# A change to a kernel

A Trainium2 kernel in raw Bass. Each change is traced through the code before it is run; then its result is given, and at the end why.

## The inputs

From the reference program:

~~~python
D_MODEL = 2048
BATCH = 1
SEQ = 256
DEPTH = 1
DEC_BATCH = 8
DEC_SEQ = 8
PAST_LEN = 1024
PAGE_SIZE = 128
N_HEADS = 16
HEAD_DIM = 64
KV_HEADS = 4
NSA_WIDTH = N_HEADS * HEAD_DIM
KV_WIDTH = KV_HEADS * HEAD_DIM
ROT_DIM = HEAD_DIM // 4
ROPE_THETA = 500000.0
L_CMP = 32
STRIDE = 16
CMP_R = L_CMP // STRIDE
CMP_HIDDEN = 128
L_SEL = 64
SEL_RATIO = L_SEL // STRIDE
SEL_INNER = (L_SEL - L_CMP) // STRIDE + 1
TOP_N = 16
WINDOW = 512
WIN_QB = 128
SEL_QB = 32
SGU_WIDTH = D_MODEL // 2
SGU_GROUPS = 8
SGU_GROUP_DIM = SGU_WIDTH // SGU_GROUPS
CHUNK = 128
MIX_WIDTH = NSA_WIDTH + SGU_WIDTH
IN_COLS = NSA_WIDTH + 6 * KV_WIDTH + 3 * N_HEADS + 2 * SGU_WIDTH
N_MEM = 256
MEM_HEADS = 4
MEM_HEAD_DIM = 128
MEM_WIDTH = MEM_HEADS * MEM_HEAD_DIM
N_GROUPS = 4
EXPERTS_PER_GROUP = 4
N_EXPERTS = N_GROUPS * EXPERTS_PER_GROUP
TOP_K_IN_GROUP = 2
EXPERT_FF = 512
EPS = 1e-6
NEG_INF = -1e30
BIG = 1e9
kernel_name = 'nsa_gmlp_hybrid_step'
~~~

The reference program's inputs, by name, type and shape:

~~~text
x_prompt: float32 [1, 256, 2048]
x_sample: float32 [8, 8, 2048]
cache_cmp_k: float32 [1, 80, 128, 4, 64]
cache_cmp_v: float32 [1, 80, 128, 4, 64]
cache_sel_k: float32 [1, 80, 128, 4, 64]
cache_sel_v: float32 [1, 80, 128, 4, 64]
cache_win_k: float32 [1, 8, 512, 4, 64]
cache_win_v: float32 [1, 8, 512, 4, 64]
cache_mem_k: float32 [1, 8, 256, 4, 128]
cache_mem_v: float32 [1, 8, 256, 4, 128]
page_table: int32 [8, 8]
mem_prompt: float32 [1, 256, 2048]
w_in: float32 [1, 2048, 4656]
g_attn_norm: float32 [1, 2048]
pe_cmp_k: float32 [1, 32, 64]
w_cmp_k1: float32 [1, 2048, 128]
w_cmp_k2: float32 [1, 128, 64]
pe_cmp_v: float32 [1, 32, 64]
w_cmp_v1: float32 [1, 2048, 128]
w_cmp_v2: float32 [1, 128, 64]
g_sgu_v: float32 [1, 1024]
w_sgu: float32 [1, 8, 128, 128]
b_sgu: float32 [1, 8, 128]
g_nsa_out: float32 [1, 1024]
g_sgu_out: float32 [1, 1024]
w_out: float32 [1, 2048, 2048]
g_mem_norm: float32 [1, 2048]
g_mem_src: float32 [1, 2048]
w_mem_q: float32 [1, 2048, 512]
w_mem_k: float32 [1, 2048, 512]
w_mem_v: float32 [1, 2048, 512]
w_mem_o: float32 [1, 512, 2048]
g_moe_norm: float32 [1, 2048]
w_router_group: float32 [1, 2048, 4]
w_router_expert: float32 [1, 2048, 16]
w_exp_gate: float32 [1, 16, 2048, 512]
w_exp_up: float32 [1, 16, 2048, 512]
w_exp_down: float32 [1, 16, 512, 2048]
g_final: float32 [2048]
~~~

## The kernel

This version passes the check below. Parts that the changes do not touch are left out, as marked.

~~~python
from contextlib import ExitStack, contextmanager
import concourse.bass as bass
import numpy as np
from concourse import mybir
F32 = mybir.dt.float32
I32 = mybir.dt.int32
ALU = mybir.AluOpType
ACT = mybir.ActivationFunctionType
AX = mybir.AxisListType.X
D = 2048
P = 128
KC = D // P
SEQ = 256
NB = 8
NT = 8
NS = NB * NT
# ... lines 17 to 20 left out
HD = 64
NG = 4
NJ = NH // NG
KVW = NG * HD
# ... lines 25 to 30 left out
NCP = NSUBP - 1
STRIDE_ROWS = PAGE // STRIDE
LSEL = 64
NBLK = PAST // LSEL
WIN = 512
SW = 1024
# ... lines 37 to 43 left out
NE = 16
# ... lines 45 to 48 left out
SCALE = HD ** -0.5
# ... lines 50 to 53 left out
TILES = 3
TOK = SEQ + NS
TURNS_MAX = NE + 2 * (SEQ + NS) // NS
# ... lines 57 to 59 left out
    rows = np.zeros((TILES, P))
    rows[0], rows[1] = p, P + p
    rows[2] = PAST + p % NT
# ... lines 63 to 91 left out
        "tile_over": np.tile(np.array([-1.0, NS, 2 * NS, 3 * NS, 4 * NS]), (P, 1)),
        "before": np.tile((np.arange(NE)[None, :] < np.arange(NE)[:, None]).reshape(1, -1) * 1.0, (P, 1)),
        "turn_no": np.tile(np.arange(TURNS_MAX + 2) * 1.0, (P, 1)),
        "pair_no": np.tile(np.arange(TURNS_MAX // 2) * 2.0, (P, 1)),
        "slot_no": np.tile(np.arange(P) % NS * 1.0, (P, 1)),
# ... lines 97 to 111 left out
        self.sem, self.n, self.turn, self.eng = sem, 0, 0, None
    def on(self, eng):
        self.eng = eng
        return self
    def link(self, ins):
        self.n += 1
        ins.then_inc(self.sem, 1)
        self.eng.wait_ge(self.sem, self.turn + self.n)
    @contextmanager
    def loop(self, i, turns, per):
        start, self.turn = self.n, i * per
        yield
        assert self.n - start == per, self.n - start
        self.n, self.turn = start + turns * per, 0
def trunk(nc, A, out, scratch, const_at):
    top = ExitStack()
    with top:
        def sb(scope, name, shape, dt=F32):
            return scope.enter_context(nc.sbuf_tensor(name, shape, dt))
        kept_sems, phase_sems = [], []
        def sem(name, keep=False):
            handle = nc.alloc_semaphore(name=name)
            (kept_sems if keep else phase_sems).append(handle)
            return handle
# ... lines 136 to 139 left out
        bank2 = [top.enter_context(nc.psum_tensor(f"bank2_{i}", [P, 1024], F32)) for i in range(4)]
        bank = [bank2[i // 2][:, 512 * (i % 2):512 * (i % 2) + 512] for i in range(8)]
# ... lines 142 to 145 left out
        def cst(name, **dims):
            a, n = const_at[name]
            v = const[:, a:a + n]
            return v.rearrange(dims.pop("to"), **dims) if dims else v
# ... lines 150 to 159 left out
        window_out = sem("window_out", True)
# ... lines 161 to 173 left out
        right = lambda name, shape: w1_scope.enter_context(nc.sbuf_tensor(name, shape, F32, side="right"))
# ... lines 175 to 179 left out
        hT = in_scope.enter_context(nc.sbuf_tensor("hT", [P, KC, TOK], F32, side="right"))
        wbuf = [raw[:, :, :].rearrange("p u (c n) -> p (u c) n", n=512),
                in_scope.enter_context(nc.sbuf_tensor("w_in1", [P, KC * IN_WIDE], F32, side="right"))]
# ... lines 183 to 190 left out
        with ExitStack() as scope:
# ... lines 192 to 205 left out
            NORMS = [(mem_x[:, r, :], P, mem_loaded[r], gain_src, hmT[:, :, r * P:(r + 1) * P], hn[:, r, :]) for r in range(2)] \
# ... lines 207 to 234 left out
                def _(act):
                    for k, (src, rows, loaded, _, _, to) in enumerate(NORMS):
                        act.wait_ge(loaded, 16)
                        if k >= 3:
                            act.wait_ge(turned, 4 * (k - 2))
                        act.activation(to, src, ACT.Square, accum_out=ms[0:rows, k:k + 1]).then_inc(squared, 1)
                        act.wait_ge(scaled, k + 1)
                        act.activation(ms[0:rows, k:k + 1], ms[0:rows, k:k + 1], ACT.Sqrt).then_inc(rooted, 1)
                    for k in range(4):
                        act.wait_ge(mem_made, k + 1)
                        act.copy(mem_kv[:, k % 2, MW * (k // 2):MW * (k // 2) + MW], bank[4 * (k // 2) + k % 2]).then_inc(mem_kept, 1)
# ... lines 246 to 432 left out
                def _(pool):
                    pool.memset(QQ[NS:P, 2, :], 0.0).then_inc(blank_q, 1)
                    pool.memset(Z[NS:P, 2, :], 0.0).then_inc(blank_q, 1)
                    pool.wait_ge(ready, made(NT_IN - 1, P3))
                    pool.wait_ge(w_summed, added(NT_IN - 1, T4))
                    for turn in range(2):
                        gather_cmp(pool, turn)
# ... lines 440 to 723 left out
                def _(sp):
                    sp.dma_start(const[:, P:GAP_END], A["const"][:, P:GAP_END]).then_inc(pages_loaded, 16)
                    sp.dma_start(pages[:, :], A["page_table"].rearrange("b n -> (b n)").unsqueeze(0)).then_inc(pages_loaded, 16)
                    sp.wait_ge(gates_stored, 16)
                    for h in range(NH):
                        sp.dma_start(gates_ht[h * NT:(h + 1) * NT, :, :],
                                     scratch["gates"][:, 3 * h:3 * h + 3].rearrange("(b t) c -> t b c", b=NB)).then_inc(gates_loaded, 16)
                    for u in range(2):
                        src = out[("cmp_k_p", "cmp_v_p")[u]][0, 0].rearrange("(n s) g d -> n (s g d)", s=STRIDE)
                        for v in range(2):
                            sp.wait_ge(regrouped[v], NB + u - 1)
                        sp.dma_start(raw[0:NSUBP, u, :], src).then_inc(prompt_loaded[u], 16)
                    sp.wait_ge(gates_loaded, 16 * NH)
                    sp.wait_ge(pages_loaded, 32)
                    first_pages.extend(ids_of(sp, 0))
                @block.gpsimd
                def _(pool):
                    for u in range(2):
                        pool.tensor_tensor(w_both[:, u, :, :], w1[:, u, 0:8, :], w1[:, u, 8:16, :], ALU.add).then_inc(w_summed, 1)
                    pool.memset(q_bd[:, :, :, :], 0.0)
                    pool.memset(qr_bd[:, :, :, :], 0.0).then_inc(bd_zero, 1)
                    for turn in range(2, NB):
                        for v in range(2):
                            pool.wait_ge(regrouped[v], turn - 1)
                        gather_cmp(pool, turn)
# ... lines 749 to 831 left out
                    def activate(turn):
                        heads, nk = heads_of(turn)
                        act.wait_ge(hid_added, turn + 1)
                        act.activation(hid[:, 0:heads * nk], hid[:, 0:heads * nk], ACT.Silu,
                                       bias=pe_bias[:, turn % 2:turn % 2 + 1]).then_inc(hid_ready, 1)
# ... lines 837 to 1082 left out
                    def step(b, u, i, left):
                        for n, blocks in enumerate(PBLOCKS):
                            act.wait_ge(p_turned, b * 4 + n + 1)
                            full = [k for k, x in enumerate(blocks) if x[2] == P]
                            part = [k for k, x in enumerate(blocks) if x[2] < P]
                            for k in part:
                                act.copy(pT[0:NS, blocks[k][0], :], bank[6 + n % 2][0:NS, k * P:k * P + P])
                            a, z, slot = full[0], full[-1] + 1, blocks[full[0]][0]
                            act.copy(pT[:, slot:slot + z - a, :], bank[6 + n % 2][:, a * P:z * P].rearrange("p (k r) -> p k r", r=P)).then_inc(p_copied, 1)
                        if left > 1:
                            copy_keys(act, act.copy, 0, b + 2, range(4))
                        if left:
                            exps(b + 1, 1 - u)
                        if left > 1:
                            copy_keys(act, act.copy, 0, b + 2, range(4, 6))
                        if left:
                            act.wait_ge(o_made[u], i + 1)
                            values(b + 1)
# ... lines 1101 to 1164 left out
                    def step(b, u, i, left):
                        if left:
                            take(b + 1, 1 - u)
                            if left > 1:
                                queries(b + 2)
                                copy_keys(dve, dve.tensor_copy, 1, b + 2)
                            normalise(b + 1, 1 - u)
                        dve.wait_ge(o_made[u], i + 1)
                        for g in range(NG):
                            rows = slice(32 * g, 32 * g + 32)
                            ins = dve.tensor_copy(o_s[rows, b, :],
                                                  bank[3][rows, 256 + HD * (g % 2):256 + HD * (g % 2) + HD])
                        ins.then_inc(o_kept, 1)
                        if left:
                            compressed(b + 1)
# ... lines 1180 to 1183 left out
        mix = mix_scope.enter_context(nc.sbuf_tensor("mix", [P, TILES, D], F32, side="right"))
        with ExitStack() as scope:
# ... lines 1186 to 1219 left out
            with nc.Block() as block:
                @block.sync
                def _(sp):
                    sp.dma_start(w_s, A["w_sgu"][0].rearrange("g t s -> t g s")).then_inc(ws_loaded, 16)
                    sp.dma_start(b_s[:, :], A["b_sgu"][0]).then_inc(ws_loaded, 16)
                    for b in range(NB):
                        sp.dma_start(scratch["moe_y"][b * NT:b * NT + NT, 0:SW].rearrange("t (h d) -> h t d", d=HD), o_s[:, b, :]).then_inc(o_stored, 16)
                    sp.wait_ge(o_stored, 16 * NB)
                    sp.dma_start(mix[0:NS, 2, 0:SW], scratch["moe_y"][0:NS, 0:SW]).then_inc(o_placed, 16)
                    sp.wait_ge(o_placed, 16)
# ... lines 1230 to 1344 left out
                def _(act):
                    def exps(n):
                        r, c, j = STEPS[n]
                        act.wait_ge(s_taken, n + 1)
                        for y in range(4):
                            v = maps[n % 4][:, y, 0:(r + 1) * P]
                            ins = act.activation(v, v, ACT.Exp, scale=-1.0, bias=stat[:, n % 4, 0, y:y + 1], accum_out=stat[:, n % 4, 1, y:y + 1])
# ... lines 1352 to 1388 left out
                def _(dve):
                    own = dve_steps.on(dve)
                    def take(n):
# ... lines 1392 to 1397 left out
                        for y in range(4):
                            ins = dve.tensor_tensor_reduce(out=maps[n % 4][:, y, 0:keys], in0=bank2[u][:, :].rearrange("p (y k) -> p y k", y=4)[:, y, 0:keys],
                                                           in1=causal, scale=-SCALE, scalar=HUGE, op0=ALU.add, op1=ALU.min,
                                                           accum_out=stat[:, n % 4, 0, y:y + 1])
                        ins.then_inc(s_taken, 1)
# ... lines 1403 to 1411 left out
                    def compressed():
                        wide = lambda v: v.unsqueeze(3).to_broadcast([P, 2, 16, NCP])
                        dve.wait_ge(c_scored, 1)
                        for r in range(2):
                            ins = dve.scalar_tensor_tensor(out=s_c[:, r, :, :], in0=bank[4][:, 240 * r:240 * r + 240].rearrange("p (h k) -> p h k", h=16), scalar=SCALE,
# ... lines 1417 to 1420 left out
                        dve.tensor_tensor(s_c[:, :, :, :], s_c[:, :, :, :], wide(stat_c[:, 0]), ALU.subtract).then_inc(c_centred, 1)
                    def compressed_weights():
# ... lines 1423 to 1429 left out
                        for r in range(2):
                            gate = Z[:, r, C_G:C_G + 48].rearrange("p (c g j x) -> p c j g x", c=2, g=2, j=NJ)[:, :, :, :, 0]
                            w = stat_c[:, 2, r, :].rearrange("p (c j g) -> p c j g", c=2, j=NJ)
                            ins = dve.tensor_tensor(w, w, gate, ALU.mult)
# ... lines 1434 to 1441 left out
                    for g in range(2):
                        half = slice(64 * g, 64 * g + 64)
                        ins = dve.tensor_copy(kc_bd[half, :, g, :], kcT_p[half, :, :])
                    ins.then_inc(kc_ready, 1)
                    def mask_weights(m):
                        dve.wait_ge(ws_turned, m + 1)
                        dve.tensor_tensor(wsT[:, 4 * m:4 * m + 4, :], bank[(5, 7)[m]].rearrange("p (g t) -> p g t", g=4),
                                          cst("tri").unsqueeze(1).to_broadcast([P, 4, P]), ALU.mult).then_inc(masked, 1)
# ... lines 1450 to 1459 left out
                    def gate_part(k):
                        dve.wait_ge(mixed, k + 1)
                        held = bank[GATE_BANK[k]]
                        for i in range(2 if k < 4 else 4):
# ... lines 1464 to 1469 left out
                            ins = dve.scalar_tensor_tensor(out=mix[rows, tiles, SW + P * g:SW + P * g + P], in0=made, scalar=bias,
                                                           in1=Z[rows, tiles, C_U + P * g:C_U + P * g + P], op0=ALU.add, op1=ALU.mult)
                        ins.then_inc(gated, 1)
# ... lines 1473 to 1502 left out
        pairs = sb(top, "pairs", [1, 2], I32)
        experts = sb(top, "experts", [1, TURNS_MAX + 2], I32)
        ahead = sb(top, "ahead", [1, TURNS_MAX + 2], I32)
        rows_at = sb(top, "rows_at", [P, TURNS_MAX + 2, 3], I32)
# ... lines 1507 to 1509 left out
        W = sb(top, "W", [P, 3, KC * 512])
        ring = nc.alloc_sbuf_tensor_at("ring", [P, 5, KC * 512], F32, offset=ring_at)
# ... lines 1512 to 1515 left out
        g_loaded, u_loaded, d_loaded, gu_used, d_used = ([sem(f"e_{n}{q}") for q in range(4)]
                                                         for n in ("g_loaded", "u_loaded", "d_loaded", "gu_used", "d_used"))
        w_u = ring[:, 3, :].rearrange("p (c n) -> p c n", n=FF)
        w_d = W[:, 1, :].rearrange("p (c n) -> p c n", n=D)
# ... lines 1520 to 1532 left out
        with ExitStack() as scope:
# ... lines 1534 to 1537 left out
            ms = sb(scope, "ms_late", [P, 2, TILES])
# ... lines 1539 to 1541 left out
            w_o = W[:, 0, :].rearrange("p (c n) -> p c n", n=D)
            m_keyT = W[:, 1, :].rearrange("p (h b k) -> p h b k", h=MH, b=NB)
            hn_moe = W[:, 1, 0:TILES * D].rearrange("p (r n) -> p r n", n=D)
            o_rows = W[:, 1, TILES * D:TILES * D + 2 * MW].rearrange("p (m n) -> p m n", m=2)
            junk_moe = W[:, 1, TILES * D + 2 * MW:TILES * D + 3 * MW]
            m_k = W[:, 2, :].rearrange("p (b k n) -> p b k n", b=NB, k=2)
            m_v = m_k
            junk = o_mT[:, :, :].rearrange("p h t -> p (h t)")[:, 0:SW]
# ... lines 1550 to 1554 left out
            q_bd = flat[:, 5120:6144].rearrange("p (b h r) -> p b h r", b=NB, h=MH)
            tiled = lambda name, b: A[name][0, b].rearrange("(k p) h d -> p k (h d)", p=P)
# ... lines 1557 to 1562 stand in the diff
            x_again, wq_loaded, mk_loaded, mv_loaded, hn_stored = (sem("late_" + n) for n in (
                "x_again", "wq_loaded", "mk_loaded", "mv_loaded", "hn_stored"))
            squared, scaled, rooted, normed, turned, drained, made, added = (sem("late_" + n) for n in (
                "squared", "scaled", "rooted", "normed", "turned", "drained", "made", "added"))
# ... lines 1567 to 1574 left out
            with nc.Block() as block:
                @block.sync
                def _(sp):
# ... lines 1578 to 1585 left out
                    sp.dma_start(w_r[:, :, 0:4], w_view("w_router_group")).then_inc(wr_loaded, 16)
                    sp.dma_start(w_r[:, :, 4:20], w_view("w_router_expert")).then_inc(wr_loaded, 16)
# ... lines 1588 to 1593 stand in the diff
                    for b in range(NB):
                        sp.dma_start(m_v[:, b], tiled("cache_mem_v", b)).then_inc(mv_loaded, 16)
                    sp.wait_ge(hq_made, MH)
                    for n in range(4):
# ... lines 1598 to 1603 stand in the diff
                                sp.wait_ge(g_loaded[q], 16)
                            sp.dma_start(*load).then_inc(g_loaded[q], 16)
                    for r in range(TILES):
                        if r == 2:
                            sp.wait_ge(made, 24)
                            for q, load in enumerate(gate_loads(2)):
                                sp.wait_ge(g_loaded[q], 32)
                                sp.dma_start(*load).then_inc(g_loaded[q], 16)
                        sp.wait_ge(normed, 2 * TILES + r)
# ... lines 1613 to 1618 stand in the diff
                def _(pe):
                    def turn(kind, r):
                        if kind != MIX or r:
                            pe.wait_ge(normed, TILES * kind + r)
                        for j in range(4):
# ... lines 1624 to 1626 left out
                            for c in range(4):
                                mm = pe.transpose(bank[T_BANKS[kind][j % 2]][:, c * P:c * P + ROWS[r]],
                                                  hn_of(kind, r)[:, 4 * j + c:D:KC], ident[0:ROWS[r], 0:ROWS[r]])
# ... lines 1630 to 1728 left out
                    def w_o_block(r, n):
# ... lines 1730 to 1733 left out
                        product(bank[4 + n], o_mT, r, MH, lambda c, cols: w_o[:, c, 512 * n + cols.start:512 * n + cols.stop]).then_inc(made, 1)
# ... lines 1735 to 1756 left out
                    def logits(r):
                        pe.wait_ge(drained, 24 + 4 * r + 4)
                        for c in range(KC):
                            lane = slice(32 * (c % 4), 32 * (c % 4) + 32)
# ... lines 1761 to 1769 left out
                def _(act):
                    def square(k, to, src, total):
                        if k:
                            act.wait_ge(squared, k)
                        act.activation(to, src, ACT.Square, accum_out=total).then_inc(squared, 1)
                    def root(k, v):
                        act.wait_ge(scaled, k + 1)
                        act.activation(v, v, ACT.Sqrt).then_inc(rooted, 1)
# ... lines 1778 to 1796 left out
                    def exps(n):
                        act.wait_ge(max_ready, n + 1)
                        src = SCORES[n].rearrange("p (j k) -> p j k", k=NMEM)
                        for j in range(PARTS[n]):
                            act.activation(maps[n][:, j, :], src[:, j, :], ACT.Exp, scale=MSCALE, bias=stat[:, n, 0, j:j + 1],
                                           accum_out=stat[:, n, 1, j:j + 1]).then_inc(exp_ready, 1)
# ... lines 1803 to 1827 left out
                    for h in range(MH):
                        ins = act.copy(o_mT[:, h, SEQ:SEQ + 32].rearrange("p (b t) -> p b t", b=4),
# ... lines 1830 to 1838 left out
                def _(dve):
# ... lines 1840 to 1847 left out
                    def add(to, r, n):
                        cols = x[0:ROWS[r], r, 512 * n:512 * n + 512]
# ... lines 1850 to 1866 left out
                    for r in range(TILES + 1):
                        if r == 1:
                            drain(MIX, 0)
                        if 1 <= r < TILES:
# ... lines 1871 to 1875 left out
                            for j in range(2):
                                part = mix[0:rows, r, SW * j:SW * j + SW]
                                ins = dve.tensor_scalar(part, part, ms_mix[0:rows, r, j:j + 1], None, ALU.mult)
# ... lines 1879 to 1929 left out
                    for h in range(MH):
                        ins = dve.tensor_copy(o_mT[:, h, SEQ + 32:SEQ + 64].rearrange("p (b t) -> p b t", b=4),
# ... lines 1932 to 1946 left out
        with ExitStack() as scope:
            side = lambda scope, name, shape: scope.enter_context(nc.sbuf_tensor(name, shape, F32, side="right"))
            part = side(scope, "part", [P, TILES * P])
            PAIRS = 2 * TILES
# ... lines 1951 to 1979 left out
            with nc.Block() as block:
                @block.sync
                def _(sp):
                    for q, load in enumerate(up_loads(0)):
                        sp.dma_start(*load).then_inc(u_loaded[q], 16)
                    sp.wait_ge(hn_stored, 16 * TILES)
                    for q, load in enumerate(down_loads(0)):
                        sp.dma_start(*load).then_inc(d_loaded[q], 16)
                @block.tensor
                def _(pe):
                    pe.wait_ge(parts_kept, 1)
                    for r in range(TILES):
                        mm = pe.matmul(bank[0][:, 20 * r:20 * r + 20], part[:, r * P:(r + 1) * P], cst("lane_sum"), start=True, stop=True)
                    mm.then_inc(logits_made, 1)
                    pe.wait_ge(sel_ready, 1)
                    for q in range(TILES):
                        mm = pe.matmul(bank[0][:, 0:NE], cst("ones"), both[:, q, :], start=(q == 0), stop=(q == TILES - 1))
                    mm.then_inc(totals_made, 1)
                    flat = both[:, :, :].rearrange("p r e -> p (r e)")
                    pe.matmul(bank[1][:, 0:3 * NE], cst("tri_strict"), flat, start=True, stop=False)
                    pe.matmul(bank[1][:, NE:3 * NE], cst("ones"), flat[:, 0:2 * NE], start=False, stop=False)
                    mm = pe.matmul(bank[1][:, 2 * NE:3 * NE], cst("ones"), flat[:, 0:NE], start=False, stop=True)
                    mm.then_inc(rank_made, 1)
                    pe.wait_ge(planes_ready, 1)
                    for j in range(PAIRS):
                        rows = P if j < 4 else NS
                        mm = pe.matmul(bank[2][:, 0:3 * (TURNS_MAX + 2)], slot_hot[0:rows, j, :], planes[0:rows, j, :, :].rearrange("p v t -> p (v t)"),
                                       start=(j == 0), stop=(j == PAIRS - 1))
                    mm.then_inc(table_made, 1)
                @block.scalar
                def _(act):
                    act.wait_ge(g_centred, 1)
                    act.activation(eg[:, :, :], eg[:, :, :], ACT.Exp).then_inc(g_exp, 1)
                    act.wait_ge(e_centred, 1)
                    act.activation(m[:, 5, :], m[:, 4, :], ACT.Exp).then_inc(e_exp, 1)
                @block.vector
                def _(dve):
# ... lines 2017 to 2032 left out
                    dve.tensor_tensor(eg[:, :, :], g, wide(m[:, 0, :], 4), ALU.subtract).then_inc(g_centred, 1)
# ... lines 2034 to 2042 left out
                    dve.tensor_tensor(m[:, 4, :], m[:, 3, :], m[:, 2, :], ALU.subtract).then_inc(e_centred, 1)
                    for k in range(2):
                        ins = dve.tensor_tensor(sel[:, :, k, :].rearrange("p r (g j) -> p r g j", g=4),
# ... lines 2046 to 2049 left out
                    dve.tensor_tensor(both[:, :, :], both[:, :, :], wide(cst("valid"), NE), ALU.mult).then_inc(sel_ready, 1)
# ... lines 2051 to 2060 left out
                                        cst("tile_over").unsqueeze(1).to_broadcast([P, NE, 5]), ALU.is_gt))
                    L(dve.reduce_sum(tiles[:, :], over[:, :, :], AX))
                    L(dve.tensor_tensor(prior[:, :, :], cst("before", to="p (e f) -> p e f", e=NE),
                                        tiles[:, :].unsqueeze(1).to_broadcast([P, NE, NE]), ALU.mult))
                    L(dve.reduce_sum(start_at[:, :], prior[:, :, :], AX))
                    dve.wait_ge(rank_made, 1)
                    for r in range(TILES):
                        ins = dve.tensor_tensor(pick[:, 0, 2 * r:2 * r + 2, :], bank[1][:, NE * r:NE * r + NE].unsqueeze(1).to_broadcast([P, 2, NE]),
# ... lines 2069 to 2080 left out
                                        cst("tile_over")[:, 1:5].unsqueeze(1).to_broadcast([P, PAIRS, 4]), ALU.is_ge))
# ... lines 2082 to 2090 left out
                    for v, value in enumerate((cst("token1"), cst("place1"), wts[:, :, :].rearrange("p r k -> p (r k)"))):
                        ins = dve.tensor_tensor(planes[:, :, v, :], turn_hot[:, :, :], value.unsqueeze(2).to_broadcast([P, PAIRS, TURNS_MAX + 2]), ALU.mult)
                    ins.then_inc(planes_ready, 1)
                    dve.wait_ge(table_made, 1)
                    table = bank[2][:, 0:3 * (TURNS_MAX + 2)].rearrange("p (v t) -> p v t", v=3)
                    dve.tensor_scalar(token_at[:, :], table[:, 0, :], -1.0, 0.0, ALU.add, ALU.max)
                    L(dve.tensor_scalar(blank[:, :], table[:, 1, :], 0.5, float(BLANK), ALU.is_lt, ALU.mult))
                    dve.tensor_copy(rows_at[:, 0:2, 0], token_at[:, 0:2])
                    dve.tensor_tensor(rows_at[:, 2:, 0], token_at[:, 2:], blank[:, 2:], ALU.add)
                    for h in range(2):
                        dve.scalar_tensor_tensor(out=rows_at[:, :, 1 + h], in0=table[:, 1, :], scalar=cst("lane")[:, h:h + 1], in1=blank[:, :],
# ... lines 2102 to 2104 left out
        with ExitStack() as scope:
            side = lambda name, shape, dt=F32: scope.enter_context(nc.sbuf_tensor(name, shape, dt, side="right"))
            hT = side("hT_e", [P, 2, KC, NS])
# ... lines 2108 to 2113 stand in the diff
            y = const[:, P:P + 2048].rearrange("p (u h n) -> p u h n", u=2, h=2)
            actT = const[:, P + 2048:P + 2048 + 4 * NS].rearrange("p (k r) -> p k r", k=4)
            pe_passed, slot_ready, h_turned, h_copied, silu_ready, act_ready, a_turned, a_copied, y_copied_a, y_copied_d, y_stored = (
# ... lines 2117 to 2131 stand in the diff
                    expert_of = lambda turn: sp.value_load(experts[0:1, bass.ds(turn, 1)], min_val=0, max_val=NE - 1)
                    ahead_of = lambda turn: sp.value_load(ahead[0:1, bass.ds(turn, 1)], min_val=2, max_val=NE - 1)
                    n = sp.value_load(pairs[0:1, 0:1], min_val=NE // 2, max_val=TURNS_MAX // 2)
                    def load_up(turn, e, previous):
                        for q, (dst, src) in enumerate(up_loads(e)):
                            sp.wait_ge(gu_used[q], turn)
                            sp.dma_start(dst, src, cond=(e > previous)).then_inc(u_loaded[q], 16)
                    def load_down(turn, e, previous):
                        for q, (dst, src) in enumerate(down_loads(e)):
                            sp.wait_ge(d_used[q], turn)
                            sp.dma_start(dst, src, cond=(e > previous)).then_inc(d_loaded[q], 16)
                    def load_gate_ahead(turn):
                        following, before = ahead_of(turn), ahead_of(turn - 1)
                        for q, (dst, src) in enumerate(gate_loads(following)):
                            sp.wait_ge(g_loaded[q], turn * 16 + 32)
                            sp.dma_start(dst, src, cond=(following > before)).then_inc(g_loaded[q], 16)
# ... lines 2148 to 2151 left out
                        load_down(turn, e, previous)
                    loads(1)
# ... lines 2154 to 2169 stand in the diff
                        pool.tensor_copy(from_row[:, u:u + 1], rows_at[:, bass.ds(turn, 1), 0]).then_inc(slot_ready, 1)
                        pool.wait_ge(slot_ready, turn + 1)
                        pool.sem_inc(pool_passed, 1)
                        pool.indirect_dma_start(out=rows_in, out_offset=None, in_=scratch["hn"],
                                                in_offset=bass.IndirectOffsetOnAxis(ap=from_row[0:NS, u:u + 1], axis=0),
                                                bounds_check=SEQ + NS - 1, oob_is_err=False).then_inc(gathered, 16)
                    gather(0, 0)
                    y_rows = scratch["moe_y"].rearrange("r (n c) -> (r n) c", c=512)
                    def step(turn, u, i):
                        pool.wait_ge(h_turned, turn * 2 + 2)
                        gather(turn + 1, 1 - u)
                        pool.wait_ge(y_stored, turn * 32)
                        pool.tensor_copy(to_row[:, u, :], rows_at[:, bass.ds(turn, 1), 1:3].rearrange("p o c -> p (o c)")).then_inc(to_ready, 1)
                        pool.wait_ge(to_ready, turn + 1)
                        pool.wait_ge(y_copied_a, turn + 1)
                        pool.wait_ge(y_copied_d, turn + 1)
                        pool.sem_inc(pool_passed, 1)
# ... lines 2187 to 2193 stand in the diff
                    def turn_rows(turn):
                        pe.wait_ge(gathered, turn * 16 + 16)
                        pe.sem_inc(pe_passed, 1)
                        for h in range(2):
                            for k in range(8):
                                mm = pe.transpose(bank[6 + h][:, k * NS:k * NS + NS], rows_in[:, 8 * h + k:D:KC], ident[UP, UP])
                            mm.then_inc(h_turned, 1)
                    def gate_up(turn, u, e):
                        w_g = ring[:, bass.ds(gate_unit(e), 1), :].rearrange("p o (c n) -> p (o c) n", n=FF)
                        pe.wait_ge(h_copied, turn * 2 + 2)
                        for q in range(4):
                            pe.wait_ge(g_loaded[q], turn * 16 + 16)
                            pe.wait_ge(u_loaded[q], turn * 16 + 16)
                            pe.sem_inc(pe_passed, 1)
# ... lines 2208 to 2210 left out
                            mm.then_inc(gu_used[q], 1)
                    def down(turn, u):
                        pe.wait_ge(act_ready, turn + 1)
                        pe.sem_inc(pe_passed, 1)
# ... lines 2215 to 2218 left out
                        pe.wait_ge(y_copied_a, turn)
                        pe.wait_ge(y_copied_d, turn)
                        for q in range(4):
                            pe.wait_ge(d_loaded[q], turn * 16 + 16)
                            for n in range(4):
                                lane = slice(NS * (n % 2), NS * (n % 2) + NS)
                                mm = pe.matmul(bank[2 * u + n // 2][lane, :], actT[:, q, :], w_d[:, q, 512 * n:512 * n + 512], start=(q == 0), stop=(q == 3))
                            mm.then_inc(d_used[q], 1)
                    expert_of = lambda turn: pe.value_load(experts[0:1, bass.ds(turn, 1)], min_val=0, max_val=NE - 1)
                    last = pe.value_load(pairs[0:1, 1:2], min_val=NE // 2 - 1, max_val=TURNS_MAX // 2 - 1)
# ... lines 2229 to 2235 left out
                    with pe.Fori(0, last) as i:
                        for u in range(2):
                            between(i * 2 + u, u)
# ... lines 2239 to 2244 stand in the diff
                        act.wait_ge(gu_used[3], turn + 1)
                        act.wait_ge(act_ready, turn)
                        act.activation(gate[UP, :], bank[4 + u][0:NS, :], ACT.Silu).then_inc(silu_ready, 1)
                        act.wait_ge(a_turned, turn + 1)
                        act.copy(actT, bank[5 - u][:, 0:4 * NS].rearrange("p (k r) -> p k r", k=4)).then_inc(a_copied, 1)
# ... lines 2250 to 2256 stand in the diff
                        for h in range(2):
                            dve.wait_ge(h_turned, turn * 2 + h + 1)
# ... lines 2259 to 2297 stand in the diff
                        dve.wait_ge(squared, k + 1)
                        dve.tensor_scalar(ms[rows, r:r + 1], ms[rows, r:r + 1], 1.0 / D, EPS, ALU.mult, ALU.add).then_inc(scaled, 1)
                        dve.wait_ge(rooted, k + 1)
                        own.link(dve.reciprocal(ms[rows, r:r + 1], ms[rows, r:r + 1]))
                        if k == 0:
# ... lines 2303 to 2324 stand in the diff
    + [(k + "_s", (1, NB, NT, NG, HD)) for k in ("cmp_k", "cmp_v", "sel_k", "sel_v")] \
    + [(k + "_s", (1, NB, WIN, NG, HD)) for k in ("win_k", "win_v")] + [("sgu_v_s", (1, NB, NT, SW))]
_SCRATCH = {"gates": (NS, 48), "hn": (SEQ + NS, D), "slots": ((3 * NE + 1) * P, 4), "moe_y": (2 * TILES * P, D)}
def kernel(**inputs):
# ... lines 2329 to 2340 left out
    scratch = {n: nc.dram_tensor(f"scratch_{n}", shape, F32, kind="Internal").ap() for n, shape in _SCRATCH.items()}
# ... lines 2342 to 2344 left out
~~~

## The check

Each version is built for the chip and then run in the instruction-level simulator with its race detector on. The run must end, and the outputs must be finite and agree with the reference within bounds. A version can fail by a data race, a semaphore race, a deadlock, NaN or inf, wrong values, a read of memory that it has not written, or a refusal by the build. The simulator fills memory that was never written with NaN and refuses most reads of bytes that still belong to an earlier tile.

## Change 1, to the kernel above

~~~diff
--- before.py
+++ after.py
@@ -1557,6 +1557,8 @@
             ROWS = [P, P, NS]
             PARTS = [MH, MH, 2]
             SCORES = [bank2[2][:, :], bank2[3][:, :], bank[3]]
+            blank_rows = sb(scope, "blank_rows", [P, 256])
+            blank_ready, blank_stored = sem("late_blank_ready"), sem("late_blank_stored")
             block_loaded = [sem(f"late_block_loaded{n}") for n in range(3)]
             first_loaded = [sem(f"late_first_loaded{q}") for q in range(4)]
             wo_loaded = [sem(f"late_wo_loaded{n}") for n in range(4)]
@@ -1588,6 +1590,10 @@
                     for n in range(2, 4):
                         sp.wait_ge(made, 3 * (n - 1))
                         sp.dma_start(w_blocks[n], w_out[:, :, 512 * n:512 * n + 512]).then_inc(block_loaded[n - 1], 16)
+                    sp.wait_ge(blank_ready, 1)
+                    for a in range(0, 2 * TILES * P, P):
+                        sp.dma_start(scratch["moe_y"][a:a + P].rearrange("p (n c) -> p n c", c=256),
+                                     blank_rows[:, :].unsqueeze(1).to_broadcast([P, D // 256, 256])).then_inc(blank_stored, 16)
                     sp.wait_ge(made, 9)
                     sp.dma_start(w_q, w_view("w_mem_q")).then_inc(wq_loaded, 16)
                     sp.wait_ge(keys_turned, 16)
@@ -1598,6 +1604,7 @@
                         sp.dma_start(w_o[:, :, 512 * n:512 * n + 512],
                                      A["w_mem_o"][0].rearrange("(c p) n -> p c n", p=P)[:, :, 512 * n:512 * n + 512]).then_inc(wo_loaded[n], 16)
                     sp.wait_ge(o_made, 3)
+                    sp.wait_ge(blank_stored, 16 * 2 * TILES)
                     for e in range(2):
                         for q, load in enumerate(gate_loads(e)):
                             if e:
@@ -1613,6 +1620,7 @@
                         sp.dma_start(scratch["hn"][r * P:r * P + ROWS[r]], hn_of(MOE, r)).then_inc(hn_stored, 16)
                 @block.gpsimd
                 def _(pool):
+                    pool.memset(blank_rows[:, :], 0.0).then_inc(blank_ready, 1)
                     pool.wait_ge(turned, 24)
                     pool.memset(q_bd, 0.0).then_inc(bd_zero, 1)
                 @block.tensor
@@ -2108,6 +2116,8 @@
             gate = side("gate", [P, FF])
             from_row = side("from_row", [P, 2], I32)
             to_row = side("to_row", [P, 2, 2], I32)
+            token = side("token", [P, 6])
+            own_rows = side("own_rows", [P, 5, NS])
             to_ready = sem("e_to_ready")
             UP = slice(NS, P)
             rows_in = x[UP, 2, :]
@@ -2117,15 +2127,26 @@
                 sem("e_" + n) for n in ("pe_passed", "slot_ready", "h_turned", "h_copied", "silu_ready", "act_ready", "a_turned", "a_copied",
                                         "y_copied_a", "y_copied_d", "y_stored"))
             gathered = sem("e_gathered")
+            token_ready, token_split, own_ready, own_moved, pre_added, summed = (sem("e_" + n) for n in (
+                "token_ready", "token_split", "own_ready", "own_moved", "pre_added", "summed"))
+            junk = w_d[:, 0, :]
+            ms = side("f_ms", [P, TILES])
+            squared, scaled, rooted, ready, stored = (sem("f_" + n) for n in ("squared", "scaled", "rooted", "ready", "stored"))
+            ORDER = [2, 0, 1]
+            MOVED = {2: 2, 0: 0, 1: 2}
             gf_loaded = sem("f_gf_loaded")
             y_loaded = [sem(f"f_y_loaded{r}") for r in range(TILES)]
             y2 = [ring[:, unit, :].rearrange("p (r n) -> p r n", n=D) for unit in (gate_unit(NE - 3), gate_unit(NE - 2))]
             gf = y2[0][:, 3, :]
-            def turns(eng, body):
-                n = eng.value_load(pairs[0:1, 0:1], min_val=NE // 2, max_val=TURNS_MAX // 2)
-                with eng.Fori(0, n) as i:
+            def last_pair(eng):
+                return eng.value_load(pairs[0:1, 1:2], min_val=NE // 2 - 1, max_val=TURNS_MAX // 2 - 1)
+            def turns(eng, body, final):
+                last = last_pair(eng)
+                with eng.Fori(0, last) as i:
                     for u in range(2):
                         body(i * 2 + u, u, i)
+                body(last * 2, 0, last)
+                final(last * 2 + 1)
             with nc.Block() as block:
                 @block.sync
                 def _(sp):
@@ -2154,16 +2175,23 @@
                     with sp.Fori(1, n) as i:
                         for u in range(2):
                             loads(i * 2 + u)
+                    last = last_pair(sp)
                     for q in range(4):
-                        sp.wait_ge(gu_used[q], n * 2)
+                        sp.wait_ge(gu_used[q], last * 2 + 1)
                         sp.wait_ge(g_loaded[q], n * 32 + 32)
                     sp.dma_start(gf, A["g_final"].partition_broadcast(P)).then_inc(gf_loaded, 16)
-                    sp.wait_ge(y_stored, n * 64)
-                    for r in (2, 0, 1):
+                    sp.wait_ge(y_stored, last * 64 + 32)
+                    for r in ORDER:
                         rows = P if r < 2 else NS
                         for k in range(2):
                             a = (k * TILES + r) * P
                             sp.dma_start(y2[k][0:rows, r, :], scratch["moe_y"][a:a + rows]).then_inc(y_loaded[r], 16)
+                    for k, r in enumerate(ORDER):
+                        sp.wait_ge(ready, k + 1)
+                        dst = out["y_p"][0, r * P:(r + 1) * P] if r < 2 else out["y_s"].rearrange("b t n -> (b t) n")
+                        sp.dma_start(dst, x[0:(P if r < 2 else NS), r, :]).then_inc(stored, 16)
+                    sp.wait_ge(stored, 16 * TILES)
+                    sp.wait_ge(window_out, 32 * NB)
                 @block.gpsimd
                 def _(pool):
                     def gather(turn, u):
@@ -2187,7 +2215,11 @@
                         for h in range(2):
                             pool.indirect_dma_start(out=y_rows, out_offset=bass.IndirectOffsetOnAxis(ap=to_row[:, u, h:h + 1], axis=0),
                                                     in_=y[:, u, h, :], in_offset=None, bounds_check=8 * TILES * P - 1, oob_is_err=False).then_inc(y_stored, 16)
-                    turns(pool, step)
+                    def final(turn):
+                        pool.tensor_copy(token[:, 0:1], rows_at[:, bass.ds(turn, 1), 0]).then_inc(token_ready, 1)
+                        pool.wait_ge(h_turned, turn * 2 + 2)
+                        gather(turn + 1, 0)
+                    turns(pool, step, final)
                     pool.wait_ge(gathered, 16)
                 @block.tensor
                 def _(pe):
@@ -2239,6 +2271,21 @@
                     between(last * 2, 0)
                     turn_rows(last * 2 + 2)
                     down(last * 2 + 1, 1)
+                    pe.wait_ge(own_ready, 1)
+                    pe.wait_ge(h_copied, last * 4 + 6)
+                    pe.wait_ge(y_copied_a, last * 2 + 2)
+                    pe.wait_ge(y_copied_d, last * 2 + 2)
+                    pe.sem_inc(pe_passed, 1)
+                    rows_of = own_rows[:, :, :].rearrange("p k j -> p (k j)")
+                    for k, r in enumerate(ORDER):
+                        if k == 2:
+                            pe.wait_ge(summed, 1)
+                        rows = P if r < 2 else NS
+                        for n in range(4):
+                            lane = slice(NS * (n % 2), NS * (n % 2) + NS)
+                            mm = pe.matmul(bank2[MOVED[r] + n // 2][0:rows, 512 * (n % 2):512 * (n % 2) + 512], rows_of[lane, P * r:P * r + rows],
+                                           y[lane, 1, n // 2, :], start=True, stop=True)
+                        mm.then_inc(own_moved, 1)
                 @block.scalar
                 def _(act):
                     def step(turn, u, i):
@@ -2250,7 +2297,18 @@
                         act.wait_ge(d_used[3], turn + 1)
                         act.wait_ge(y_stored, turn * 32)
                         act.copy(y[:, u, 0, :], bank[2 * u]).then_inc(y_copied_a, 1)
-                    turns(act, step)
+                    def final(turn):
+                        step(turn, 1, None)
+                        act.copy(y[:, 1, 1, :], bank[3]).then_inc(y_copied_d, 1)
+                    turns(act, step, final)
+                    for k, r in enumerate(ORDER):
+                        act.wait_ge(summed, k + 1)
+                        if k:
+                            act.wait_ge(squared, k)
+                        rows = P if r < 2 else NS
+                        act.activation(junk[0:rows], x[0:rows, r, :], ACT.Square, accum_out=ms[0:rows, r:r + 1]).then_inc(squared, 1)
+                        act.wait_ge(scaled, k + 1)
+                        act.activation(ms[0:rows, r:r + 1], ms[0:rows, r:r + 1], ACT.Sqrt).then_inc(rooted, 1)
                 @block.vector
                 def _(dve):
                     def drain(turn, u):
@@ -2259,39 +2317,40 @@
                             dve.tensor_tensor(hT[:, u, 8 * h:8 * h + 8, :], bank[6 + h].rearrange("p (c r) -> p c r", c=8),
                                               gain_moe[:, 8 * h:8 * h + 8].unsqueeze(2).to_broadcast([P, 8, NS]), ALU.mult).then_inc(h_copied, 1)
                     drain(0, 0)
-                    def step(turn, u, i):
+                    def activate(turn, u):
                         dve.wait_ge(silu_ready, turn + 1)
                         dve.scalar_tensor_tensor(out=gate[UP, :], in0=bank[4 + u][UP, :],
                                                  scalar=row_w[UP, bass.ds(turn, 1)], in1=gate[UP, :],
                                                  op0=ALU.mult, op1=ALU.mult).then_inc(act_ready, 1)
                         drain(turn + 1, 1 - u)
+                    def step(turn, u, i):
+                        activate(turn, u)
                         dve.wait_ge(d_used[3], turn + 1)
                         dve.wait_ge(y_stored, turn * 32)
                         dve.tensor_copy(y[:, u, 1, :], bank[2 * u + 1]).then_inc(y_copied_d, 1)
-                    turns(dve, step)
-        with ExitStack() as scope:
-            junk = w_d[:, 0, :]
-            ms = sb(scope, "f_ms", [P, TILES])
-            summed, squared, scaled, rooted, ready, stored = (sem("f_" + n) for n in (
-                "summed", "squared", "scaled", "rooted", "ready", "stored"))
-            ORDER = [2, 0, 1]
-            with nc.Block() as block:
-                @block.sync
-                def _(sp):
-                    for k, r in enumerate(ORDER):
-                        sp.wait_ge(ready, k + 1)
-                        dst = out["y_p"][0, r * P:(r + 1) * P] if r < 2 else out["y_s"].rearrange("b t n -> (b t) n")
-                        sp.dma_start(dst, x[0:(P if r < 2 else NS), r, :]).then_inc(stored, 16)
-                    sp.wait_ge(stored, 16 * TILES)
-                    sp.wait_ge(window_out, 32 * NB)
-                @block.vector
-                def _(dve):
+                    def final(turn):
+                        activate(turn, 1)
+                        dve.wait_ge(token_ready, 1)
+                        dve.tensor_copy(token[:, 1:2], token[:, 0:1])
+                        dve.tensor_tensor(token[:, 2:6], token[:, 0:1].to_broadcast([P, 4]), cst("tile_over")[:, 1:5], ALU.subtract).then_inc(token_split, 1)
+                        dve.wait_ge(token_split, 1)
+                        dve.tensor_tensor(own_rows[:, :, :], cst("slot_no")[:, 0:NS].unsqueeze(1).to_broadcast([P, 5, NS]),
+                                          token[:, 1:6].unsqueeze(2).to_broadcast([P, 5, NS]), ALU.is_equal).then_inc(own_ready, 1)
+                        for k, r in enumerate(ORDER):
+                            rows = P if r < 2 else NS
+                            dve.wait_ge(y_loaded[r], 32)
+                            dve.tensor_tensor(x[0:rows, r, :], x[0:rows, r, :], y2[0][0:rows, r, :], ALU.add).then_inc(pre_added, 1)
+                            dve.wait_ge(pre_added, 2 * k + 1)
+                            dve.tensor_tensor(x[0:rows, r, :], x[0:rows, r, :], y2[1][0:rows, r, :], ALU.add).then_inc(pre_added, 1)
+                    turns(dve, step, final)
                     own = dve_steps.on(dve)
                     def add(r):
                         rows = P if r < 2 else NS
-                        dve.wait_ge(y_loaded[r], 32)
-                        own.link(dve.tensor_tensor(x[0:rows, r, :], x[0:rows, r, :], y2[0][0:rows, r, :], ALU.add))
-                        dve.tensor_tensor(x[0:rows, r, :], x[0:rows, r, :], y2[1][0:rows, r, :], ALU.add).then_inc(summed, 1)
+                        dve.wait_ge(own_moved, ORDER.index(r) + 1)
+                        for h in range(2):
+                            cols = slice(1024 * h, 1024 * h + 1024)
+                            ins = dve.tensor_tensor(x[0:rows, r, cols], x[0:rows, r, cols], bank2[MOVED[r] + h][0:rows, :], ALU.add)
+                        ins.then_inc(summed, 1)
                     def finish(k):
                         r = ORDER[k]
                         rows = slice(0, P if r < 2 else NS)
@@ -2303,22 +2362,13 @@
                             dve.wait_ge(gf_loaded, 16)
                         dve.scalar_tensor_tensor(out=x[rows, r, :], in0=x[rows, r, :], scalar=ms[rows, r:r + 1], in1=gf[rows],
                                                  op0=ALU.mult, op1=ALU.mult).then_inc(ready, 1)
+                    dve.wait_ge(pre_added, 2 * TILES)
                     add(2)
                     finish(0)
                     add(0)
                     add(1)
                     finish(1)
                     finish(2)
-                @block.scalar
-                def _(act):
-                    for k, r in enumerate(ORDER):
-                        act.wait_ge(summed, k + 1)
-                        if k:
-                            act.wait_ge(squared, k)
-                        rows = P if r < 2 else NS
-                        act.activation(junk[0:rows], x[0:rows, r, :], ACT.Square, accum_out=ms[0:rows, r:r + 1]).then_inc(squared, 1)
-                        act.wait_ge(scaled, k + 1)
-                        act.activation(ms[0:rows, r:r + 1], ms[0:rows, r:r + 1], ACT.Sqrt).then_inc(rooted, 1)
 _OUTS = [("y_p", (1, SEQ, D)), ("y_s", (NB, NT, D))] \
     + [(k + "_p", (1, 1, SEQ, NG, HD)) for k in ("cmp_k", "cmp_v", "sel_k", "sel_v", "win_k", "win_v")] \
     + [(k + "_p", (1, 1, NMEM, MH, MD)) for k in ("mem_k", "mem_v")] \
~~~

### Trace

1. The diff in order.
 - Late block: adds `blank_rows` [P,256] and the semaphores `blank_ready` and `blank_stored`. Pool zeroes it, and sp writes it over all of `scratch["moe_y"]`.
 - Expert scope: adds `token` [P,6], `own_rows` [P,5,64], six `e_` semaphores, and the final norm's `f_` names.
 - `turns` now loops to `last`, then runs `body(last*2)` and `final(last*2+1)`.
 - sp: counts change to `last*2+1` and `last*64+32`, and the output stores move in.
 - Pool: `final` makes `token` and stores nothing.
 - PE: adds 12 matmuls from `own_rows` and `y` into bank2[0..3].
 - Act: `final` copies bank 3 and increments `y_copied_d`. The norm moves in.
 - DVE: `final` builds `own_rows` and pre-adds `y2`, and `add` reads PSUM. The separate last block is gone.

2. Zero fill. `range(0, 768, 128)` gives 6 DMAs, and `16 * 2 * TILES` is 96, so the counts agree. Each covers [128, 8, 256], which is 128 rows of 2048. The earlier use of `moe_y` (the `o_s` bounce) ends at `sp.wait_ge(o_placed, 16)`, in an earlier block. Pool's memset stands first in its stream, so sp cannot stall on `blank_ready`. sp waits for 96 inside this block, before any expert-block scatter can start.

3. Turn counts, taking n=8 and last=7. The loop runs turns 0 to 13, `body` turn 14, `final` turn 15. Pool stores turns 0 to 14, which is 15 × 32 = 480, and `last*64+32` is 480. Pool's `final` gathers turn 16, and PE's existing `turn_rows(last*2+2)` consumes it. Index 16 lies within the 28 columns of `rows_at`. At the maximum, last=12 gives turn 26, still inside.

4. Is `y[:, 1]` free for turn 15? Act's `step` waits `y_stored` for 15·32 = 480, so every prior scatter has landed. The added copy of bank 3 follows it on the same engine, after `d_used[3]` reaches 16. Both halves are therefore written by Act.

5. `y_copied_d` now has two incrementing engines. Can Act's increment stand in for DVE's? DVE gives 15 (turns 0 to 14). Act's follows `y_stored` 480, which needs Pool to have passed `y_copied_d` 15. PE's `down(15)` waits for 15, and Act's increment comes after that `down` through `d_used`. Every wait is thus met by one fixed set, and PE's new wait for 16 needs exactly Act's.

6. The weaker sp wait. `gu_used[q]` is now 15, so turn 15's gate matmuls may still run while `gf` and `y2` land in `gate_unit(13)` and `gate_unit(14)`. Which expert is turn 15? `tile_over` begins with -1 and the compare is `is_gt`, so each expert has at least one tile, and the last real tile belongs to expert 15. Gate weights are preloaded for experts 0, 1 and 2, and later ones two ahead, which implies three units, so 13, 14 and 15 differ. The body of `gate_unit` and the padding rule of `experts` are left out; printed lines agree with the early write. `g_loaded` still waits `n*32+32`, covering all gate loads.

7. The selection matrix. `slot_no` has rows of j%64, so `[:, 0:64]` is 0..63. `tile_over[1:5]` is 64,128,192,256. Then `own_rows[p,k,j]` is 1 where token = 64k+j, with k=0 from `token[:,1]`. Flattened, column t selects token t. r=2 uses columns 256..319, exactly the 320 available. Blank slots from turn 2 on have `BLANK` added and match nothing. A token appears once per expert, so no tile repeats one. `rows_at` holds all 128 partitions, both lanes, since `to_row` uses them so.

8. Are these constants intact? `y` and `actT` alias `const[:, P:P+2304]`. Both `slot_no` and `tile_over` are now read after `y` was written, so an offset inside that range would spoil them. The offsets in `const_at` and `GAP_END` are in left-out lines. Printed lines show only that P..`GAP_END` is a region loaded separately. No printed line places the routing tables in it. This stays an open risk.

9. DVE hazards in `final`. The `token` copy and the subtract write disjoint columns. `token_split` comes from the later one, and `own_rows` is made after that wait. The Trainium skill says VectorE is strict FIFO but that same-engine read-after-write needs a semaphore, which is present. Each pre-add pair is separated by `pre_added` 1, 3, 5, and `add` follows a wait for 6.

10. PE output. For n=0..3, operands start at partition 0,64,0,64, lhsT and rhs alike, each with K=64. Targets are bank2[M+n//2] column 512·(n%2), so each n has its own bank. The Trainium skill's page on PSUM warns of different row tiles in one bank at once; here the banks differ. Columns land at 512n, matching `add`'s halves.

11. Bank reuse. r=2 takes banks 4 to 7. `h_copied` ≥ last·4+6 = 34 is 2·17, so the drain of turn 16 has emptied banks 6 and 7. Bank 5 was read before `act_ready`, and bank 4 by the activation copy feeding `down`. DVE then reads 0 to 3 while PE writes 4 to 7.

12. A cycle of waits? DVE signals `own_ready` before waiting on `y_loaded`. sp's loads need Pool's turn-14 scatter, which needs DVE's `step(14)`, already issued. `add(1)` needs `own_moved` 3, which needs `summed` 1 from `add(2)`. None closes on itself.

13. The merged block. `junk` is `w_d[:, 0, :]`; Act writes it after `summed`, hence after the PE moves that follow `down`. Pool's last gather goes to `x[64:128, 2]`, disjoint from the updated `x[0:64, 2]`. `stored` and `window_out` waits remain on sp.

14. Legality and space. Pool reads SBUF only, and DVE takes one PSUM input. Growth is 1 KiB in one scope and about 1.3 KiB in another. The total cannot be formed.

15. Counts, banks and orders close. The riskiest new access is the early `y2` load, closed by `sp.wait_ge(gu_used[q], last*2+1)` with expert 15 last. The constants' offsets remain unseen. The forecast is a pass; wrong values would be the likeliest miss.

Verdict before the run: it passes the check (chance of passing: 68 in 100).

### Result

The version passed the check. It also gave the right result on a Trainium2 chip.

## Why change 1 passed

A near version failed with a data race:

~~~text
RaceCondition: Single-core race (core 0)
READ(mix) without proper synchronization with prior op WRITE(ring_6543) which is Pool instruction #20, but this READ is only synchronized with Pool instructions through #19.
Prior Instruction I-6622 :  PL Memset out=[dt.float32@ring_6543_set+32768:[[40960, 128], [1, 2048]]] mode=Const constant=0  update:S[late_blank_ready]++1
Current Instruction I-6627 :  PE Matmult out=[dt.float32@bank2_1_set+512:[[1024, 128], [1, 128]]] in=[dt.float32@const_set:[[3079, 128], [1, 128]], dt.float32@mix_set:[[6144, 128], [16, 128]]] start_tensor_calc=True stop_tensor_calc=True is_transpose=True tile_size=(128, 128) tile_position=(0, 0) 
~~~

From that version to this one (the hunks that bear on the fault; 6 others are left out):

~~~diff
--- before.py
+++ after.py
@@ -1558,5 +1558,5 @@
             PARTS = [MH, MH, 2]
             SCORES = [bank2[2][:, :], bank2[3][:, :], bank[3]]
-            blank_rows = ring[:, 4, 0:D]
+            blank_rows = sb(scope, "blank_rows", [P, 256])
             blank_ready, blank_stored = sem("late_blank_ready"), sem("late_blank_stored")
             block_loaded = [sem(f"late_block_loaded{n}") for n in range(3)]
@@ -1593,5 +1593,6 @@
                     sp.wait_ge(blank_ready, 1)
                     for a in range(0, 2 * TILES * P, P):
-                        sp.dma_start(scratch["moe_y"][a:a + P], blank_rows).then_inc(blank_stored, 16)
+                        sp.dma_start(scratch["moe_y"][a:a + P].rearrange("p (n c) -> p n c", c=256),
+                                     blank_rows[:, :].unsqueeze(1).to_broadcast([P, D // 256, 256])).then_inc(blank_stored, 16)
                     sp.wait_ge(made, 9)
                     sp.dma_start(w_q, w_view("w_mem_q")).then_inc(wq_loaded, 16)
@@ -1620,5 +1621,5 @@
                 @block.gpsimd
                 def _(pool):
-                    pool.memset(blank_rows, 0.0).then_inc(blank_ready, 1)
+                    pool.memset(blank_rows[:, :], 0.0).then_inc(blank_ready, 1)
                     pool.wait_ge(turned, 24)
                     pool.memset(q_bd, 0.0).then_inc(bd_zero, 1)
~~~

The place where the change most easily breaks is the home of the zero rows. The near version used `blank_rows = ring[:, 4, 0:D]`. The message writes `ring` at element 32768 of a 40960-element row, which is unit 4 (4 × 8192), and says that a PE transpose reading `mix` is not ordered behind this `PL Memset`. So those `ring` bytes overlap `mix`; the value of `ring_at` is not printed.

Pool's memset is first in its stream and waits for nothing. On the PE, `if kind != MIX or r` skips the `normed` wait for MIX with r = 0, so both may run at once. Not every order would save the values: a memset ahead of the read would leave zeros there, so in these bytes it would have to follow the PE's MIX reads with r = 0.

The passing version gives the rows bytes that do not overlap `mix`, `blank_rows = sb(scope, "blank_rows", [P, 256])`. A source broadcast over 8 blocks of 256 still fills each 2048-column row, and `sp.wait_ge(blank_stored, 16 * 2 * TILES)` (96) holds until all six stores land. The rule, that two names over the same bytes need an order, comes from the message; that engines run unsynchronised is on the skill pages. The near version was not run on the chip.

The trace in hindsight. The forecast was right. Step 2 came nearest: its 6 DMAs and 96 recount correctly and it closes the stall on `blank_ready`, but it never asks whose bytes `blank_rows` holds, which is where the near version broke. Step 15 ranks the early `y2` load first instead; the printed run says nothing against that load. Step 6 rested on left-out lines: the body of `gate_unit`, the three units inferred from the preloads, and the padding rule of `experts`. Step 8 rested on the unprinted offsets in `const_at`. The passing result settles both doubts for this input. The counts 480, 34 and 28 and the 15 + 1 increments of `y_copied_d` recount correctly.

To carry over. When a change adds an early, unwaited write to a scratch buffer, check whether its bytes are its own or a view of a tensor placed at a fixed offset, and what other name is live over those bytes at that time.
